# A change to a kernel

A Trainium2 kernel in raw Bass. Each change is traced through the code before it is run; then its result is given, and at the end why.

## The inputs

From the reference program:

~~~python
D_MODEL = 1024
BATCH = 1
SEQ = 256
DEPTH = 2
N_MIXERS = 3
CHUNK = 64
D_FF = 2816
LN_EPS = 1e-5
NORM_EPS = 1e-6
DN_ALPHA = (2 * DEPTH) ** 0.25
DN_BETA = (8 * DEPTH) ** -0.25
GLA_HEADS = 4
GLA_DK = D_MODEL // (2 * GLA_HEADS)
GLA_DV = D_MODEL // GLA_HEADS
GLA_KEY = GLA_HEADS * GLA_DK
GLA_VAL = GLA_HEADS * GLA_DV
GLA_RANK = 16
GLA_TAU = 16.0
GLA_SPLITS = (GLA_KEY, GLA_KEY, GLA_VAL, GLA_VAL, GLA_RANK)
RET_HEADS = 4
RET_DK = D_MODEL // RET_HEADS
RET_DV = 2 * D_MODEL // RET_HEADS
RET_KEY = RET_HEADS * RET_DK
RET_VAL = RET_HEADS * RET_DV
RET_SPLITS = (RET_KEY, RET_KEY, RET_VAL, RET_VAL)
ROPE_BASE = 10000.0
SSD_INNER = 2 * D_MODEL
SSD_HEADDIM = 64
SSD_HEADS = SSD_INNER // SSD_HEADDIM
SSD_GROUPS = 4
SSD_HPG = SSD_HEADS // SSD_GROUPS
SSD_STATE = 128
SSD_CONV = 4
SSD_CONV_DIM = SSD_INNER + 2 * SSD_GROUPS * SSD_STATE
SSD_SPLITS = (SSD_INNER, SSD_CONV_DIM, SSD_HEADS)
N_LAYERS_A = len(range(0, DEPTH, N_MIXERS))
DEPTH_2 = 1
HEAD_DIM = 64
def setup_inputs(seed=0):
    out = dict(first_inputs(seed))
    for name, value in second_inputs(seed + 1).items():
        if name != "x":
            out[name + "_2"] = value
    return out
def setup_inputs(seed=0):
    import zlib
    import numpy as np
    out = dict(_drawn_inputs(seed))
    spreads = {}
    factors = {'gla_b_gate': 5.616,
     'gla_norm_g': 8.0,
     'ret_norm_g': 24.624,
     'b_forget_2': 64.0,
     'ln1_b_2': 2.925,
     'ln2_b_2': 2.869}
    for name, (base, spread) in spreads.items():
        noise = np.random.default_rng([zlib.crc32(name.encode()), seed]).standard_normal(out[name].shape)
        drawn = base * np.exp(spread * noise) if base else spread * noise
        out[name] = __import__('jax').numpy.asarray(drawn.astype(out[name].dtype))
    for name, factor in factors.items():
        out[name] = (out[name] * factor).astype(out[name].dtype)
    return out
~~~

## The kernel

This version passes the check below. Parts that the changes do not touch are left out, as marked.

~~~python
from contextlib import ExitStack
import concourse.bass as bass
import numpy as np
from concourse import mybir
F32 = mybir.dt.float32
F32R = mybir.dt.float32r
U32 = mybir.dt.uint32
ALU = mybir.AluOpType
ACT = mybir.ActivationFunctionType
AX_X = mybir.AxisListType.X
P = 128
D = 1024
TOK = 256
TB = TOK // P
KC = D // P
NCOL = 512
TILE = 2048
POOL_COLS = 1024
# ... lines 19 to 33 left out
LN_EPS, NORM_EPS = 1e-5, 1e-6
# ... lines 35 to 52 left out
LAYER_STARTS = (N_FFN0, N_GLA, N_FFN1, N_FFN2, N_RET, N_FFN3, N_SEC, N_FF2, N_TILES)
def build(nc, io):
    ctx = ExitStack()
    with ctx:
        def sb(name, shape, dt=F32, where=ctx):
            return where.enter_context(nc.sbuf_tensor(name, shape, dt))
        def sem(name):
            return ctx.enter_context(nc.semaphore(name))
# ... lines 61 to 67 stand in the diff
        mv = sb("mean_var", [P, 8, 2])
        rstd = sb("rstd", [P, 8])
        minus_half = sb("minus_half", [P, 8])
        g_bg = sb("gla_b_gate", [P, GLA_HEADS])
        g_ss = sb("gla_sumsq", [P, 8])
        a_pick = sb("att_pick", [P, P], F32R)
        a_bf = sb("att_b_forget", [P, HEADS], F32)
# ... lines 75 to 78 left out
        w_hi = sb("weights_hi", [P, RING, TILE], F32R)
        w_lo = sb("weights_lo", [P, RING, TILE], F32R)
        raw = sb("weights_raw", [P, RING, TILE])
        x_both = sb("operand", [P, KC, 2, TOK], F32R)
        x_hi, x_lo = x_both[:, :, 0, :], x_both[:, :, 1, :]
        xn = sb("normalised", [P, TB, D])
        resid = sb("residual", [P, TB, D])
        ln_rows = sb("ln_rows", [P, 2, D])
        cst = sb("constants", [P, 4, P])
        ident, tri, later_of, ones = (cst[:, i, :] for i in range(4))
        squares = sb("squares", [P, D])
        bank = ctx.enter_context(nc.psum_tensor("psum", [P, 8, NCOL], F32))
        acc = bank[:, 0:4, :]
        work = bank[:, 4:8, :]
        x_turned = xn[:, :, :].rearrange("p b n -> p (b n)")
# ... lines 94 to 102 left out
        with ExitStack() as ph:
            g_qT = sb("gla_qT", [P, GLA_HEADS, TOK], F32, ph)
            g_kT = sb("gla_kT", [P, GLA_HEADS, TOK], F32, ph)
            g_v = sb("gla_v", [P, TB, D], F32, ph)
            g_r = sb("gla_r", [P, TB, D], F32, ph)
# ... lines 108 to 125 left out
        with ExitStack() as ph:
            r_qk = sb("ret_qkT", [P, 2, KC, TOK], F32, ph)
            r_v = sb("ret_v", [P, TB, 2 * D], F32R, ph)
            r_g = sb("ret_g", [P, TB, 2 * D], F32, ph)
# ... lines 130 to 142 left out
            r_sum = r_g[:, 0, 0:D].rearrange("p (j b t) -> p j b t", j=2, b=2)
# ... lines 144 to 146 left out
        with ExitStack() as ph:
# ... lines 148 to 176 left out
            sig = [as_pair(a_q[:, 1]), as_pair(a_k[:, 1]), squares[:, :].rearrange("p (t c) -> p t c", t=TB), a_v[:, 0]]
            gated = a_v[:, 1]
            merged = xn
        weight_loaded = [sem(f"weight_loaded{i}") for i in range(RING)]
        hi_split = sem("hi_split")
        piece_hi = sem("piece_hi")
        piece_split = sem("piece_split")
        lo_split = sem("lo_split")
        weights_used = sem("weights_used")
        pair_free = [sem("pair_free0"), sem("pair_free1")]
        x_loaded, ident_loaded = [sem("x_loaded0"), sem("x_loaded1")], sem("ident_loaded")
        warm_ready = sem("warm_ready")
        chunks_loaded = [sem(f"chunks_loaded{g}") for g in range(KC // 2)]
        quarter_loaded, half_loaded = [sem(f"quarter_loaded{k}") for k in range(3)], sem("half_loaded")
        x_hi_done, x_lo_done = sem("x_hi_done"), sem("x_lo_done")
        first_hi, first_lo = sem("first_hi"), sem("first_lo")
        consts_loaded = sem("consts_loaded")
        acc_ready = sem("acc_ready")
        evacuated, mean_ready = sem("evacuated"), sem("mean_ready")
        first_moment, surplus_ready = sem("first_moment"), sem("surplus_ready")
        var_ready, rstd_ready = sem("var_ready"), sem("rstd_ready")
        xn_ready, resid_ready = sem("xn_ready"), sem("resid_ready")
        rows_loaded = sem("rows_loaded")
        turned, turned_hi, operand_ready = sem("turned"), sem("turned_hi"), sem("operand_ready")
        silu_done, hid_done = sem("silu_done"), sem("hid_done")
        against_lo_copied, gate_summed, up_summed = sem("against_lo_copied"), sem("gate_summed"), sem("up_summed")
        hid_turned, hid_hi_done, hid_ready = sem("hid_turned"), sem("hid_hi_done"), sem("hid_ready")
        half_ready, wide_copied, last_gate_summed = sem("half_ready"), sem("wide_copied"), sem("last_gate_summed")
        dve_step, pool_step, act_step = sem("dve_step"), sem("pool_step"), sem("act_step")
        out_stored = sem("out_stored")
# ... lines 207 to 264 left out
        def _(sp):
            in_parts = lambda n, parts: io["weights"][n].rearrange("p n -> (p n)").rearrange("(k p n) -> k p n", k=parts, p=P)
            first_tile, second_tile = in_parts(0, 4), in_parts(1, 2)
            def load_chunks(g):
                sp.dma_start(x_turned[:, g * NCOL:(g + 1) * NCOL], io["x_turned"][g]).then_inc(chunks_loaded[g], 16)
            def load_quarter(k):
                sp.dma_start(raw[:, 0, k * NCOL:(k + 1) * NCOL], first_tile[k]).then_inc(quarter_loaded[k] if k < 3 else weight_loaded[0], 16)
# ... lines 272 to 278 left out
            sp.dma_start(raw[:, 1, 0:D], second_tile[0]).then_inc(half_loaded, 16)
            load_chunks(3)
            sp.dma_start(raw[:, 1, D:], second_tile[1]).then_inc(weight_loaded[1], 16)
# ... lines 282 to 284 left out
            with sp.Fori(0, rounds) as i:
                for n in range(RING, 2 * RING):
                    src = io["weights"][bass.ds(sp.snap(i * RING + n), 1)].rearrange("a p n -> (a p) n")
                    sp.wait_ge(lo_split, i * RING + (n - RING + 1))
                    sp.dma_start(raw[:, n % RING, :], src).then_inc(weight_loaded[n % RING], 16)
            for n in range(RING * (rounds + 1), N_TILES):
                sp.wait_ge(lo_split, n - RING + 1)
                sp.dma_start(raw[:, n % RING, :], io["weights"][n]).then_inc(weight_loaded[n % RING], 16)
            for tb in range(TB):
                for b in range(2):
                    cols = slice(b * NCOL, (b + 1) * NCOL)
                    sp.wait_ge(xn_ready, 4 * 7 + 2 * tb + b + 1)
                    sp.dma_start(io["out"][tb][:, cols], xn[:, tb, cols]).then_inc(out_stored, 16)
            sp.wait_ge(out_stored, 16 * 2 * TB)
        @block.gpsimd
        def _(pool):
            step = [0]
            def link(ins):
                step[0] += 1
                ins.then_inc(pool_step, 1)
                pool.wait_ge(pool_step, step[0])
            powers = [0]
            def inverse_root(out, n, var=None, scale=1.0, eps=0.0):
                powers[0] += 1
                pool.wait_ge(var_ready, powers[0])
# ... lines 310 to 317 stand in the diff
                pool.wait_ge(piece_hi, ln)
                nc.gpsimd.tensor_tensor(w_lo[:, s, 0:POOL_COLS], raw[:, s, 0:POOL_COLS], w_hi[:, s, 0:POOL_COLS].bitcast(F32),
                                        ALU.subtract).then_inc(piece_split, 1)
            def load_rows(ln):
                for j in range(2):
                    pool.dma_start(ln_rows[:, j, :], io["ln_rows"][2 * (ln - 1) + j:2 * (ln - 1) + j + 1, :]
                                   .to_broadcast([P, D])).then_inc(rows_loaded, 16)
            def residual(tb, alpha):
                nc.gpsimd.tensor_scalar(resid[:, tb, :], xn[:, tb, :], alpha, 0.0, ALU.mult, ALU.add).then_inc(resid_ready, 1)
            def layer_norm(ln):
                for tb in range(TB):
                    inverse_root(ln_rstd[:, tb:tb + 1], 1)
# ... lines 330 to 338 left out
            for tb in range(TB):
                pool.wait_ge(lo_split, 4 * tb + 8)
                pool.dma_start(xn[:, tb, :], io["x"][tb]).then_inc(x_loaded[tb], 16)
# ... lines 342 to 352 left out
            for u in range(4):
                for j in range(2):
# ... lines 355 to 358 left out
                    nc.gpsimd.tensor_tensor(qk[:, 0, :], by_cos[:, 0, :], by_sin[:, 1, :], ALU.subtract)
                    nc.gpsimd.tensor_tensor(qk[:, 1, :], by_sin[:, 0, :], by_cos[:, 1, :], ALU.add).then_inc(rope_done, 1)
            pool.wait_ge(ret_loaded, 32)
            def head_gain(h):
                pool.wait_ge(unit_copied, 3 + h)
                for tb in range(TB):
                    cols = slice(h * RET_DV, (h + 1) * RET_DV)
                    last = nc.gpsimd.tensor_tensor(r_g[:, tb, cols], r_g[:, tb, cols], r_gain, ALU.mult)
# ... lines 367 to 375 left out
            for br in range(2):
                for g, (tb, heads) in enumerate(groups):
                    pool.wait_ge(weight_ready, 3 * br + g + 1)
                    for h in heads:
                        p = a_p[:, h, block_cols(tb)]
                        last = nc.gpsimd.tensor_scalar(p, p, a_sum[:, tb, h:h + 1], 0.0, ALU.mult, ALU.add)
# ... lines 382 to 385 left out
        def _(act):
            step = [0]
            def link(ins):
                step[0] += 1
                ins.then_inc(act_step, 1)
                act.wait_ge(act_step, step[0])
            def split_hi(n, i=0, first_piece=False):
# ... lines 393 to 398 left out
                if first_piece:
                    nc.scalar.activation(w_hi[:, s, 0:POOL_COLS], raw[:, s, 0:POOL_COLS], ACT.Copy).then_inc(piece_hi, 1)
                whole = slice(POOL_COLS if first_piece else 0, 2 * D)
                nc.scalar.activation(w_hi[:, s, whole], raw[:, s, whole], ACT.Copy).then_inc(hi_split, 1)
# ... lines 403 to 408 left out
                    act.wait_ge(turned, turns[what] + 2 * tb + b + 1)
                    nc.scalar.activation(x_hi[:, 4 * b:4 * b + 4, tb * P:(tb + 1) * P],
                                         banks[:, b, :].rearrange("p (c t) -> p c t", c=4),
                                         ACT.Copy).then_inc(turned_hi, 1)
            def layer_norm(ln, end):
                for tb in range(TB):
                    act.wait_ge(mean_ready, 2 * (ln - 1) + tb + 1)
# ... lines 416 to 422 stand in the diff
                    act.wait_ge(surplus_ready, 2 * (ln - 1) + tb + 1)
                    nc.scalar.activation(ln_rstd[:, tb:tb + 1], moment[:, tb, 3:4], ACT.Identity, bias=moment[:, tb, 1:2],
                                         scale=-1.0).then_inc(var_ready, 1)
                    if ln == 8:
                        continue
                    if tb == 0 and ln != 2:
                        split_hi(end)
                    if tb == 0 and ln == 2:
                        split_hi(end + 1, first_piece=True)
                    if tb == 1:
                        split_hi(end + 2)
                    rows_hi(f"ln{ln}", tb, block_acc(tb))
                    if tb == 0 and ln != 2:
                        split_hi(end + 1, first_piece=True)
# ... lines 437 to 476 left out
            def against_lo_half(what, half, n, banks, out, scale=1.0):
# ... lines 478 to 481 left out
                nc.scalar.activation(out, against_lo(banks), ACT.Copy, scale=scale).then_inc(wide_copied, 1)
            def unit(n, u, out, func=ACT.Copy, scale=1.0):
# ... lines 484 to 486 left out
                ins = nc.scalar.activation(out, src, func, scale=scale)
                ins.then_inc(pair_free[u % 2], 1)
                split_hi(n + 4)
            def quarter_hi_first(n, k):
                cols = slice(k * NCOL, (k + 1) * NCOL)
                act.wait_ge((half_loaded if k < 2 else weight_loaded[1]) if n else quarter_loaded[k] if k < 3 else weight_loaded[0], 16)
                nc.scalar.activation(w_hi[:, n, cols], raw[:, n, cols], ACT.Copy).then_inc(first_hi if k < 3 else hi_split, 1)
# ... lines 494 to 519 left out
            link(nc.scalar.activation(g_t[:, :, :], g_t[:, :, :], ACT.Exp))
            nc.scalar.activation(g_t[:, :, :], g_t[:, :, :], ACT.Ln, bias=1.0).then_inc(ln1p_ready, 1)
            unit(n + 4, 2, as_pair(g_qT[:, :, :]), scale=GLA_DK ** -0.5)
            act.wait_ge(cum_ready, 1)
            nc.scalar.activation(k_far, k_far, ACT.Exp, scale=1.0 / GLA_TAU)
            nc.scalar.activation(q_far, g_cum[:, :, P:TOK], ACT.Exp, scale=1.0 / GLA_TAU)
            nc.scalar.activation(g_up[:, :, :], g_mid[:, :, :], ACT.Exp, scale=1.0 / GLA_TAU)
            nc.scalar.activation(g_dn[:, :, :], g_mid[:, :, :], ACT.Exp, scale=-1.0 / GLA_TAU).then_inc(exp_ready, 1)
# ... lines 528 to 531 left out
            def gained_hi(tb, b):
                act.wait_ge(turned, turns["gla"] + 2 * b + tb + 1)
                for half in range(2):
                    last = nc.scalar.activation(x_hi[:, 4 * b + half:4 * b + 4:2, tb * P:(tb + 1) * P],
                                                pairs[b][:, tb, :].rearrange("p (c t) -> p c t", c=4)[:, half::2, :],
                                                ACT.Copy, scale=g_gain[:, half:half + 1])
                last.then_inc(turned_hi, 1)
            def gate_copied(u):
                act.wait_ge(pair_free[u % 2], u // 2 + 1)
                act.sem_inc(unit_copied, 1)
            def square_sums(tb):
                for h in range(GLA_HEADS):
                    act.wait_ge(gla_o, 2 * tb + h // 2 + 1)
                    src = acc[:, 2 * tb + h // 2, (h % 2) * GLA_DV:(h % 2 + 1) * GLA_DV]
                    link(nc.scalar.activation(g_junk[:, :], src, ACT.Square,
                                              accum_out=g_ss[:, 4 * tb + h:4 * tb + h + 1]))
                act.sem_inc(var_ready, 1)
# ... lines 549 to 582 left out
            act.dma_start(r_gain, io["ret_gain"].to_broadcast([P, RET_DV])).then_inc(ret_loaded, 16)
# ... lines 584 to 593 left out
            for u in range(8, 12):
# ... lines 595 to 600 left out
                act.sem_inc(unit_copied, 1)
# ... lines 602 to 613 left out
            act.dma_start(a_bf[:, :], io["b_forget"].to_broadcast([P, HEADS])).then_inc(att_loaded, 16)
            layer_norm(6, N_SEC)
            n = N_SEC
            def part(u, out, scale=1.0, mid=None):
# ... lines 618 to 621 left out
                nc.scalar.activation(out, pairs[u % 2], ACT.Copy, scale=scale).then_inc(pair_free[u % 2], 1)
            def halves(u, banks, out, scale=1.0, mid=None, late=None):
# ... lines 624 to 636 left out
            def copy_sums():
                act.wait_ge(cum_f, 1)
                nc.scalar.activation(a_c[:, :, :], acc[:, 1, 0:TB * HEADS].rearrange("p (t h) -> p t h", t=TB), ACT.Copy)
                nc.scalar.activation(a_cT[:, 0, :], acc[0:HEAD_DIM + HEADS, 0, 0:TOK], ACT.Copy, scale=-1.0).then_inc(cT_copied, 1)
            def softmax_exp(br, g):
                tb, heads = groups[g]
                act.wait_ge(max_ready, 3 * br + g + 1)
                for h in heads:
                    ins = nc.scalar.activation(a_p[:, h, block_cols(tb)], a_p[:, h, block_cols(tb)], ACT.Exp,
                                               bias=a_max[:, 1, tb, h:h + 1], accum_out=a_sum[:, tb, h:h + 1])
# ... lines 647 to 654 left out
            def stick_abs(r):
                rows = slice(4 * r, 4 * r + 4)
                act.wait_ge(sb_masked, r + 1)
                link(nc.scalar.activation(a_pt[:, rows, :], a_p[:, rows, :], ACT.Abs))
            def stick_small(r):
                rows = slice(4 * r, 4 * r + 4)
                link(nc.scalar.activation(a_pt[:, rows, :], a_pt[:, rows, :], ACT.Exp, scale=-1.0))
            def stick_ln(r):
                rows = slice(4 * r, 4 * r + 4)
                nc.scalar.activation(a_pt[:, rows, :], a_pt[:, rows, :], ACT.Ln, bias=1.0).then_inc(sb_ln, 1)
# ... lines 665 to 673 left out
            def gate(j):
# ... lines 675 to 682 left out
                act.sem_inc(sig_done, 1)
# ... lines 684 to 698 left out
            halves(1, (pairs[1], pairs[0]), a_qi[:, 0:4, :], mid=copy_small)
            split_hi(n + 6)
            act.wait_ge(lf_in, 1)
            link(nc.scalar.activation(a_lf[:, 1], a_lf[:, 1], ACT.Exp))
            nc.scalar.activation(a_lf[:, 1], a_lf[:, 1], ACT.Ln, bias=1.0).then_inc(lf_ln, 1)
            halves(2, (pairs[1], pairs[0]), a_qi[:, 4:8, :], mid=lambda: relu_dots(0), late=lambda: relu_dots(1))
# ... lines 705 to 719 left out
            halves(8, pairs, a_q[:, 0], HEAD_DIM ** -0.5)
            split_hi(n + 20)
            pt_copy(0, (0, 2))
            halves(9, pairs, a_k[:, 0], mid=lambda: pt_copy(0, (4, 6)))
# ... lines 724 to 801 left out
        def _(dve):
            step = [0]
            def mark(ins):
                step[0] += 1
                ins.then_inc(dve_step, 1)
                return step[0]
            def link(ins):
                dve.wait_ge(dve_step, mark(ins))
            def split_lo(n, i=0):
# ... lines 811 to 813 left out
                dve.wait_ge(hi_split, i * RING + (n + 1))
                nc.vector.tensor_tensor(w_lo[:, s, :], raw[:, s, :], w_hi[:, s, :].bitcast(F32),
                                        ALU.subtract).then_inc(lo_split, 1)
            def turn_lo(what, hi, lo, banks, swap=0):
                for b in banks:
                    dve.wait_ge(turned_hi, turns[what] + b + 1)
                    pair = lambda t: t[:, 2 * b:2 * b + 2, :]
                    nc.vector.tensor_tensor(pair(lo), two(work[:, (b + swap) % 4, :]), pair(hi).bitcast(F32),
                                            ALU.subtract).then_inc(operand_ready, 1)
            def rows_lo(what, tb, banks, which=(0, 1)):
                for b in which:
                    dve.wait_ge(turned_hi, turns[what] + 2 * tb + b + 1)
                    part = lambda t: t[:, 4 * b:4 * b + 4, tb * P:(tb + 1) * P]
                    nc.vector.tensor_tensor(part(x_lo), banks[:, b, :].rearrange("p (c t) -> p c t", c=4),
                                            part(x_hi).bitcast(F32), ALU.subtract).then_inc(operand_ready, 1)
# ... lines 829 to 847 stand in the diff
                    for b in range(2):
                        if (ln, tb, b) != (8, 1, 0):
                            evacuate(tb, b)
                        if held and (tb, b) == (1, 0):
                            rows_lo("ln2", 0, block_acc(0), (0,))
                    dve.wait_ge(evacuated, 4 * (ln - 1) + 2 * tb + 2)
                    sums = [row_sum[:, 2 * tb + b:2 * tb + b + 1] for b in range(2)]
                    gap = moment[:, tb, 2:3]
# ... lines 856 to 897 stand in the diff
                        if not held or tb == 1:
                            rows_lo(f"ln{ln}", tb, block_acc(tb), (0,))
                        if tb == 1:
                            split_lo(end + 2)
                        if not held or tb == 1:
                            rows_lo(f"ln{ln}", tb, block_acc(tb), (1,))
            count = [0]
            def sum_half(what, half, banks, out, scale=1.0):
                dve.wait_ge(wide_copied, copied_value(what, half))
                return nc.vector.scalar_tensor_tensor(out=out, in0=against_hi(banks), scalar=scale, in1=out, op0=ALU.mult, op1=ALU.add)
            def ffn(n0, f):
                j0 = f * FFN_STEPS
                def hidden(j, up, i=0):
                    dve.wait_ge(silu_done, i * 3 + j + 1)
                    nc.vector.tensor_tensor(hid[:, 0:2, :], silu_g[:, :, :], up, ALU.mult).then_inc(hid_done, 1)
                def hidden_lo(j, slot, src, i=0):
                    dve.wait_ge(hid_hi_done, i * 3 + j + 1)
                    nc.vector.tensor_tensor(hid_lo[:, 2 * slot:2 * slot + 2, :], src,
                                            hid_hi[:, 2 * slot:2 * slot + 2, :].bitcast(F32),
                                            ALU.subtract).then_inc(hid_ready, 1)
# ... lines 918 to 930 left out
                def summed_step(j, i=0):
# ... lines 932 to 935 left out
                    for part, (at, banks) in enumerate(halves_of(j)):
                        dve.wait_ge(against_lo_copied, i * 6 + 2 * summed_before(f, j) + part + 1)
                        nc.vector.tensor_tensor(gate_up[:, at:at + 2, :], against_hi(banks), gate_up[:, at:at + 2, :],
                                                ALU.add).then_inc(up_summed if at else gate_summed, 1)
# ... lines 940 to 950 left out
            def quarter_lo_first(n, k):
                cols = slice(k * NCOL, (k + 1) * NCOL)
                dve.wait_ge(first_hi if k < 3 else hi_split, 3 * n + k + 1 if k < 3 else n + 1)
                nc.vector.tensor_tensor(w_lo[:, n, cols], raw[:, n, cols], w_hi[:, n, cols].bitcast(F32),
                                        ALU.subtract).then_inc(first_lo if k < 3 else lo_split, 1)
            def x_lo_first(g):
                dve.wait_ge(x_hi_done, g + 1)
                part = lambda t: t[:, 2 * g:2 * g + 2, :]
                nc.vector.tensor_tensor(part(x_lo), part(x_raw), part(x_hi).bitcast(F32), ALU.subtract).then_inc(x_lo_done, 1)
            nc.vector.memset(squares[:, 0:P], 1.0).then_inc(warm_ready, 1)
# ... lines 961 to 971 left out
            def tail_lo(lo, whole, hi, count):
                dve.wait_ge(tail_hi_done, count)
                nc.vector.tensor_tensor(lo[:, :, :], whole[:, :, :], hi[:, :, :].bitcast(F32), ALU.subtract).then_inc(tail_ready, 1)
# ... lines 975 to 977 left out
            nc.vector.tensor_tensor(second(g_tail_parts[:, :, :]), second(g_tail[:, :, :]), second(g_tail_parts[:, :, :]).bitcast(F32),
                                    ALU.subtract).then_inc(tail_ready, 1)
            split_lo(n + 3)
            split_lo(n + 4)
            link(nc.vector.memset(g_s[:, 0:TB, :, :], 0.0))
            split_lo(n + 5)
            dve.wait_ge(z_ready, 1)
            for h in range(GLA_HEADS):
                last = nc.vector.tensor_scalar(g_z[:, h, :], acc[:, h, 0:TOK], g_bg[:, h:h + 1], None, ALU.add)
            link(last)
            nc.vector.scalar_tensor_tensor(out=g_t[:, :, :], in0=g_z[:, :, :], scalar=-1.0, in1=g_z[:, :, :],
                                           op0=ALU.mult, op1=ALU.min).then_inc(naz_ready, 1)
            split_lo(n + 6)
            dve.wait_ge(ln1p_ready, 1)
            link(nc.vector.scalar_tensor_tensor(out=g_z[:, :, :], in0=g_z[:, :, :], scalar=0.0, in1=g_t[:, :, :],
                                                op0=ALU.min, op1=ALU.subtract))
            for h in range(GLA_HEADS):
                last = nc.vector.tensor_tensor_scan(g_cum[:, h, :], block_keep, g_z[:, h, :], 0.0, ALU.mult, ALU.add)
            link(last)
            cum_b = g_cum[:, :, :].rearrange("p h (b t) -> p (h b) t", t=P)
            nc.vector.tensor_tensor(k_far, g_cum[:, :, P - 1:P].to_broadcast([P, GLA_HEADS, P]), g_cum[:, :, 0:P], ALU.subtract)
            nc.vector.tensor_tensor(g_mid[:, :, :].rearrange("p h (b t) -> p (h b) t", t=P), cum_b,
                                    cum_b[:, :, CHUNK - 1:CHUNK].to_broadcast([P, TB * GLA_HEADS, P]),
                                    ALU.subtract).then_inc(cum_ready, 1)
# ... lines 1002 to 1006 left out
            nc.vector.tensor_tensor(k_far, g_kT[:, :, 0:P], k_far, ALU.mult)
            nc.vector.tensor_tensor(q_far, g_qT[:, :, P:TOK], q_far, ALU.mult)
            nc.vector.tensor_tensor(g_up[:, :, :], g_qT[:, :, :], g_up[:, :, :], ALU.mult)
            nc.vector.tensor_tensor(g_dn[:, :, :], g_kT[:, :, :], g_dn[:, :, :], ALU.mult).then_inc(dec_ready, 1)
# ... lines 1011 to 1016 left out
            def gated_output(tb):
# ... lines 1018 to 1021 left out
                for h in range(2, 4):
                    cols, src, root = head(h)
                    last = nc.vector.tensor_scalar(g_v[:, tb, cols], src, root, None, ALU.mult)
                mark(last)
                dve.wait_ge(unit_copied, 1)
                for h in range(2):
                    cols, src, root = head(h)
                    last = nc.vector.scalar_tensor_tensor(out=g_v[:, tb, cols], in0=src, scalar=root, in1=g_r[:, tb, cols],
                                                          op0=ALU.mult, op1=ALU.mult)
                last.then_inc(mixed, 1)
            def gated_rest():
                dve.wait_ge(dve_step, step[0])
                dve.wait_ge(unit_copied, 2)
                for tb in range(TB):
                    cols = slice(2 * GLA_DV, 4 * GLA_DV)
                    nc.vector.tensor_tensor(g_v[:, tb, cols], g_v[:, tb, cols], g_r[:, tb, cols], ALU.mult).then_inc(mixed, 1)
            def gained_lo(tb, b):
                dve.wait_ge(turned_hi, turns["gla"] + 2 * b + tb + 1)
                for half in range(2):
                    part = lambda t: t[:, 4 * b + half:4 * b + 4:2, tb * P:(tb + 1) * P]
                    last = nc.vector.scalar_tensor_tensor(
                        out=part(x_lo), in0=pairs[b][:, tb, :].rearrange("p (c t) -> p c t", c=4)[:, half::2, :],
                        scalar=g_gain[:, half:half + 1], in1=part(x_hi).bitcast(F32), op0=ALU.mult, op1=ALU.subtract)
# ... lines 1045 to 1063 left out
            def values_lo(u, copied):
                dve.wait_ge(pair_free[u % 2], copied)
                cols = slice(max(u - 4, 0) * NCOL, (max(u - 4, 0) + 1) * NCOL)
                nc.vector.tensor_tensor(v_lo[:, :, cols], pairs[u % 2], r_v[:, :, cols].bitcast(F32), ALU.subtract).then_inc(v_split, 1)
# ... lines 1068 to 1086 left out
            for u in range(5, 8):
# ... lines 1088 to 1091 left out
                if u == 6:
                    dve.wait_ge(rs_hi, 1)
                    nc.vector.tensor_tensor(s_lo, r_s, s_hi.bitcast(F32), ALU.subtract).then_inc(rs_split, 1)
                if u == 5:
                    for h in range(RET_HEADS):
                        dve.wait_ge(rs_ready, h + 1)
                        nc.vector.tensor_tensor(r_s[:, h, :], acc[:, h, 0:CAUSAL], decay[:, h, :],
                                                ALU.mult).then_inc(rs_decayed, 1)
# ... lines 1100 to 1108 left out
            def normed_output(tb):
# ... lines 1110 to 1117 left out
                dve.sem_inc(ret_normed, 1)
            def gated_head(h):
                dve.wait_ge(gate_ready, h + 1)
                cols = slice(h * RET_DV, (h + 1) * RET_DV)
                nc.vector.tensor_tensor(r_o[:, :, cols], r_o[:, :, cols], r_g[:, :, cols], ALU.mult).then_inc(mixed, 1)
            def quarter_lo(h):
                for b in range(2):
                    c = 4 * h + 2 * b
                    dve.wait_ge(turned_hi, turns["ret"] + 2 * h + b + 1)
                    nc.vector.tensor_tensor(r_lo[:, c:c + 2, :], two(quarter_pair[h][:, b, :]), ret_hi(c).bitcast(F32),
                                            ALU.subtract).then_inc(operand_ready, 1)
# ... lines 1129 to 1157 left out
            def index_scores(p):
# ... lines 1159 to 1172 left out
                dve.sem_inc(dots_used, 1)
# ... lines 1174 to 1178 left out
            def logits(br, g):
# ... lines 1180 to 1188 left out
                for h in heads:
                    b, i = h % 2, (h - heads[0]) // 2
                    src = acc[:, 2 * ((g + br) % 2) + b, i * width:(i + 1) * width]
                    last = nc.vector.tensor_tensor_reduce(
                        out=a_p[:, h, cols], in0=src, in1=a_p[:, h, cols] if br == 0 else causal[:, cols],
                        scale=1.0, scalar=-3.4e38, op0=ALU.add, op1=ALU.max, accum_out=a_max[:, 0, tb, h:h + 1])
                link(last)
                hs = slice(heads[0], heads[-1] + 1)
                if br == 0:
                    nc.vector.tensor_scalar(a_max[:, 1, tb, hs], a_max[:, 0, tb, hs], -1.0, None, ALU.mult).then_inc(max_ready, 1)
# ... lines 1199 to 1201 left out
                nc.vector.tensor_tensor(a_max[:, 1, tb, hs], a_c[:, tb, hs], a_max[:, 0, tb, hs], ALU.subtract).then_inc(max_ready, 1)
# ... lines 1203 to 1211 left out
            def out_lo(br):
                dve.wait_ge(o_hi_done, br + 1)
                part = lambda t: as_pair(t[:, 4 * br:4 * br + 4, :])
                nc.vector.tensor_tensor(part(a_ol), acc[:, 0:2, :], part(a_oh).bitcast(F32), ALU.subtract).then_inc(o_done, 1)
            strict4 = a_strict[:, :].rearrange("p (h c) -> p h c", h=1).to_broadcast([P, 4, CAUSAL])
            z = acc[:, 0:4, 0:CAUSAL]
            def stick_mask(r):
                dve.wait_ge(sb_z, r + 1)
                nc.vector.tensor_tensor(a_p[:, 4 * r:4 * r + 4, :], z, strict4, ALU.add).then_inc(sb_masked, 1)
# ... lines 1221 to 1225 left out
            def stick_logs(r):
                rows = slice(4 * r, 4 * r + 4)
                nc.vector.tensor_tensor(a_p[:, rows, :], a_pt[:, rows, :], a_p[:, rows, :], ALU.subtract).then_inc(sb_l, 1)
            def stick_lo(r):
                dve.wait_ge(sb_hi, r + 1)
                rows = slice(4 * r, 4 * r + 4)
                nc.vector.tensor_tensor(l_lo[:, rows, :], a_p[:, rows, :], l_hi[:, :, :].bitcast(F32), ALU.subtract).then_inc(sb_lo, 1)
            def stick_sum(r):
                dve.wait_ge(sb_later, r + 1)
                rows = slice(4 * r, 4 * r + 4)
                nc.vector.tensor_tensor(a_p[:, rows, :], a_pt[:, rows, :], z, ALU.add).then_inc(sb_t, 1)
            def gate_product(j):
# ... lines 1238 to 1243 left out
                dve.sem_inc(up_used, 1)
                dve.sem_inc(pair_free[u % 2], 1)
                if b:
                    link(nc.vector.tensor_tensor(dst, dst, gated, ALU.add))
                if b == 2:
                    dve.sem_inc(merged_ready, 1)
            tail_lo(a_tail_lo, a_tail, a_tail_hi, 2)
            def halves(u, half, out, scale=1.0):
                order = (1, 0) if u < 8 else (0, 1)
                sum_half(f"sec{u}", half, pairs[order[half]], out[:, 2 * half:2 * half + 2, :], scale).then_inc(pair_free[order[half]], 1)
# ... lines 1254 to 1259 left out
            nc.vector.scalar_tensor_tensor(out=a_lf[:, 1], in0=a_lf[:, 0], scalar=-1.0, in1=a_lf[:, 0],
                                           op0=ALU.mult, op1=ALU.min).then_inc(lf_in, 1)
# ... lines 1262 to 1285 left out
            nc.vector.scalar_tensor_tensor(out=a_cT[:, 1, :], in0=acc[0:HEAD_DIM + HEADS, 0, 0:TOK], scalar=-1.0,
                                           in1=a_cT[:, 0, :].bitcast(F32), op0=ALU.mult, op1=ALU.subtract).then_inc(cT_split, 1)
# ... lines 1288 to 1370 left out
            def square(j, up, i=0):
                dve.wait_ge(silu_done, i * 3 + j + 1)
                nc.vector.tensor_tensor(as_pair(hid[:, :, :]), as_pair(hid[:, :, :]), up, ALU.mult).then_inc(hid_done, 1)
            def summed_square(s, i=0):
                for part, (at, banks) in enumerate(wide_halves(s)):
                    dve.wait_ge(against_lo_copied, i * 6 + 2 * (summed_before(4, 1) + s - 1) + part + 1)
                    nc.vector.tensor_tensor(gate_up[:, at:at + 2, :], against_hi(banks), gate_up[:, at:at + 2, :],
                                            ALU.add).then_inc(up_summed if at else gate_summed, 1)
# ... lines 1379 to 1381 left out
                nc.vector.scalar_tensor_tensor(out=hid[:, :, :], in0=gate_up[:, :, :], scalar=0.0, in1=gate_up[:, :, :],
                                               op0=ALU.max, op1=ALU.mult).then_inc(hid_done, 1)
            def hidden2_lo(j, slot, src, i=0):
                dve.wait_ge(hid_hi_done, i * 3 + j + 1)
                part = lambda t: as_pair(t[:, 4 * slot:4 * slot + 4, :])
                nc.vector.tensor_tensor(part(hid_lo), src, part(hid_hi).bitcast(F32), ALU.subtract).then_inc(hid_ready, 1)
# ... lines 1388 to 1406 left out
        def _(pe):
# ... lines 1408 to 1426 left out
            def first_unit(n, out, what, turn_second):
                for tb in range(TB):
                    t = slice(tb * P, (tb + 1) * P)
                    for s in range(2):
                        slot = slot_of(n + s)
                        chunks = [(4 * s + k, slice(k * NCOL, (k + 1) * NCOL)) for k in range(4)]
                        def hi_by_hi():
                            pe.wait_ge(hi_split, n + s + 1)
# ... lines 1435 to 1444 left out
                        def hi_by_lo(last):
                            pe.wait_ge(lo_split, n + s + 1)
# ... lines 1447 to 1463 left out
            def tokens_unit(n, out, i=0, between={}):
                for s in range(2):
                    slot = slot_of(n + s)
                    pe.wait_ge(lo_split, i + (n + s + 1))
# ... lines 1468 to 1477 left out
            def features_unit(n, out, i=0, between={}):
                for s in range(2):
                    slot = slot_of(n + s)
                    pe.wait_ge(lo_split, i + (n + s + 1))
# ... lines 1482 to 1490 left out
            def features_both(n, banks, i=0, between=None):
                for s in range(2):
# ... lines 1493 to 1496 left out
                    pe.wait_ge(hi_split, i + (n + s + 1))
# ... lines 1498 to 1500 left out
                    pe.wait_ge(lo_split, i + (n + s + 1))
# ... lines 1502 to 1505 left out
            def features_halves(n, banks, before, what, plain_second=False, between={}):
                for half in range(2):
                    before[half]()
                    plain = half and plain_second
                    for s in range(2):
# ... lines 1511 to 1519 left out
                        else:
                            if not half:
                                pe.wait_ge(hi_split, n + s + 1)
# ... lines 1523 to 1527 left out
                            if not half:
                                pe.wait_ge(lo_split, n + s + 1)
# ... lines 1530 to 1536 left out
            def first_down(n, chunks, blocks, summed):
                slot = slot_of(n)
                pe.wait_ge(lo_split, n + 1)
# ... lines 1540 to 1549 left out
            def down(n, h_hi, h_lo, chunks, first, final, i=0, ready=None):
                slot = slot_of(n)
                pe.wait_ge(lo_split, i + (n + 1))
# ... lines 1553 to 1562 left out
            def block_product(n, ready, value, chunks, first=False, final=None, hooks={}):
                tiles = len(chunks) // 2
                for tb in range(TB):
# ... lines 1566 to 1570 left out
                    for j, (s, k, half) in enumerate(order):
                        slot = slot_of(n + s)
                        if j == 0 or s > max(at[0] for at in order[:j]):
                            pe.wait_ge(lo_split, n + s + 1)
# ... lines 1575 to 1631 left out
            def opening_unit(out):
# ... lines 1633 to 1637 left out
                def hi_by_hi(n, k):
                    pe.wait_ge(x_hi_done, 2 * n + k // 2 + 1)
                    pe.wait_ge(first_hi if k < 3 else hi_split, 3 * n + k + 1 if k < 3 else n + 1)
# ... lines 1641 to 1644 left out
                def hi_by_lo(n, k):
                    pe.wait_ge(first_lo if k < 3 else lo_split, 3 * n + k + 1 if k < 3 else n + 1)
# ... lines 1647 to 1899 left out
            def merge_unit(j, between={}):
# ... lines 1901 to 1908 left out
                pe.wait_ge(lo_split, m + 1)
# ... lines 1910 to 2055 left out
def _constants():
# ... lines 2057 to 2066 left out
    for h in range(RET_HEADS):
        gap = t[None, :] - t[:, None]
# ... lines 2069 to 2071 left out
    gap = np.concatenate([i[:, None] - i[None, :], P + i[:, None] - t[None, :]], 1)
    before = np.where(np.concatenate([i[:, None] < t[None, :], i[:, None] < i[None, :]], 1), 0.0, NEG)
# ... lines 2074 to 2110 left out
~~~

## The check

Each version is built for the chip and then run in the instruction-level simulator with its race detector on. The run must end, and the outputs must be finite and agree with the reference within bounds. A version can fail by a data race, a semaphore race, a deadlock, NaN or inf, wrong values, a read of memory that it has not written, or a refusal by the build. The simulator fills memory that was never written with NaN and refuses most reads of bytes that still belong to an earlier tile.

## Change 1, to the kernel above

~~~diff
--- before.py
+++ after.py
@@ -61,7 +61,6 @@
         row_sum = sb("row_sum", [P, 2 * TB])
         minus_mean = sb("minus_mean", [P, TB])
         scaled_mean = sb("scaled_mean", [P, TB, 2])
-        mean_shift = sb("mean_shift", [P, 2])
         moment = sb("moment", [P, TB, 4])
         ln_rstd = sb("ln_rstd", [P, TB])
         stats = sb("stats", [P, 8, 6])
@@ -310,8 +309,6 @@
                 if var is not None:
                     link(nc.gpsimd.tensor_scalar(out, var, scale, eps, ALU.mult, ALU.add))
                 nc.gpsimd.tensor_tensor(out, out, minus_half[:, 0:n], ALU.pow).then_inc(rstd_ready, 1)
-            nc.gpsimd.memset(mean_shift[:, 0:1], (LN_EPS / NCOL) ** 0.5)
-            nc.gpsimd.memset(mean_shift[:, 1:2], 0.0)
             link(nc.gpsimd.memset(minus_half[:, :], -0.5))
             def split_lo_piece(n, ln):
                 s = slot_of(n)
@@ -416,7 +413,7 @@
                     for b in range(2):
                         cols = slice(b * NCOL, (b + 1) * NCOL)
                         act.wait_ge(evacuated, 4 * (ln - 1) + 2 * tb + b + 1)
-                        link(nc.scalar.activation(squares[:, cols], xn[:, tb, cols], ACT.Square, bias=scaled_mean[:, tb, b:b + 1],
+                        link(nc.scalar.activation(squares[:, cols], acc[:, 2 * tb + b, :], ACT.Square, bias=scaled_mean[:, tb, b:b + 1],
                                                   scale=D ** -0.5, accum_out=moment[:, tb, b:b + 1]))
                         if b == 0:
                             act.sem_inc(first_moment, 1)
@@ -829,19 +826,18 @@
             def layer_norm(ln, end, scale):
                 dve.wait_ge(rows_loaded, 32 * ln)
                 def evacuate(tb, b):
-                    cols = slice(b * NCOL, (b + 1) * NCOL)
+                    cols, sums = slice(b * NCOL, (b + 1) * NCOL), row_sum[:, 2 * tb + b:2 * tb + b + 1]
                     if (tb, b) == (1, 1):
                         dve.wait_ge(weights_used, end)
                     else:
                         dve.wait_ge(acc_ready, 3 * (ln - 1) + 2 * tb + b + 1)
                     nc.vector.scalar_tensor_tensor(
-                        out=xn[:, tb, cols], in0=acc[:, 2 * tb + b, :], scalar=scale, in1=resid[:, tb, cols],
-                        op0=ALU.mult, op1=ALU.add, accum_out=row_sum[:, 2 * tb + b:2 * tb + b + 1]).then_inc(evacuated, 1)
+                        out=acc[:, 2 * tb + b, :], in0=acc[:, 2 * tb + b, :], scalar=scale, in1=resid[:, tb, cols],
+                        op0=ALU.mult, op1=ALU.add, accum_out=sums).then_inc(evacuated, 1)
                     if b == 0:
                         dve.wait_ge(evacuated, 4 * (ln - 1) + 2 * tb + 1)
-                        nc.vector.scalar_tensor_tensor(
-                            out=scaled_mean[:, tb, :], in0=row_sum[:, 2 * tb:2 * tb + 1].to_broadcast([P, 2]), scalar=-2 * D ** -1.5,
-                            in1=mean_shift[:, :], op0=ALU.mult, op1=ALU.add).then_inc(mean_ready, 1)
+                        nc.vector.tensor_scalar(scaled_mean[:, tb, 0:1], sums, -2 * D ** -1.5, (LN_EPS / NCOL) ** 0.5, ALU.mult, ALU.add)
+                        nc.vector.tensor_scalar(scaled_mean[:, tb, 1:2], sums, -2 * D ** -1.5, None, ALU.mult).then_inc(mean_ready, 1)
                 for tb in range(TB):
                     dve.wait_ge(resid_ready, 2 * (ln - 1) + tb + 1)
                     held = ln == 2
@@ -856,42 +852,38 @@
                     nc.vector.tensor_scalar(gap, sums[1], sums[0], 1.0 / D, ALU.subtract, ALU.mult)
                     link(nc.vector.tensor_scalar(minus_mean[:, tb:tb + 1], sums[0], sums[1], -1.0 / D, ALU.add, ALU.mult))
                     dve.wait_ge(first_moment, 2 * (ln - 1) + tb + 1)
-                    nc.vector.scalar_tensor_tensor(out=moment[:, tb, 3:4], in0=gap, scalar=gap, in1=moment[:, tb, 0:1],
-                                                   op0=ALU.mult, op1=ALU.subtract).then_inc(surplus_ready, 1)
-                    halves = [slice(b * NCOL, (b + 1) * NCOL) for b in range(2)]
-                    def centre(cols):
-                        link(nc.vector.scalar_tensor_tensor(
-                            out=resid[:, tb, cols], in0=xn[:, tb, cols], scalar=minus_mean[:, tb:tb + 1],
-                            in1=ln_rows[:, 0, cols], op0=ALU.add, op1=ALU.mult))
-                    def normalise(cols):
+                    nc.vector.tensor_scalar(moment[:, tb, 3:4], gap, gap, moment[:, tb, 0:1], ALU.mult, ALU.subtract).then_inc(surplus_ready, 1)
+                    def centre(b):
+                        return mark(nc.vector.scalar_tensor_tensor(
+                            out=acc[:, 2 * tb + b, :], in0=acc[:, 2 * tb + b, :], scalar=minus_mean[:, tb:tb + 1],
+                            in1=ln_rows[:, 0, b * NCOL:(b + 1) * NCOL], op0=ALU.add, op1=ALU.mult))
+                    def normalise(b):
+                        cols = slice(b * NCOL, (b + 1) * NCOL)
                         nc.vector.scalar_tensor_tensor(
-                            out=xn[:, tb, cols], in0=resid[:, tb, cols], scalar=ln_rstd[:, tb:tb + 1],
+                            out=xn[:, tb, cols], in0=acc[:, 2 * tb + b, :], scalar=ln_rstd[:, tb:tb + 1],
                             in1=ln_rows[:, 1, cols], op0=ALU.mult, op1=ALU.add).then_inc(xn_ready, 1)
-                    apart = ln < 8 and tb == 1
                     def split_lo_rest(cols):
                         s = slot_of(end + 1)
                         return nc.vector.tensor_tensor(w_lo[:, s, cols], raw[:, s, cols], w_hi[:, s, cols].bitcast(F32), ALU.subtract)
                     if held and tb == 1:
                         dve.wait_ge(hi_split, end + 2)
                         split_lo_rest(slice(POOL_COLS, POOL_COLS + NCOL))
-                    centre(halves[0] if apart else slice(0, D))
+                    centre(0)
                     if held and tb == 1:
                         rows_lo("ln2", 0, block_acc(0), (1,))
-                    elif ln < 8 and tb == 1:
-                        dve.wait_ge(hi_split, end + 2)
-                        split_lo_rest(slice(POOL_COLS, POOL_COLS + NCOL))
+                    centred = centre(1)
                     if ln == 8 and tb == 0:
                         dve.wait_ge(resid_ready, 2 * ln)
                         evacuate(1, 0)
                     count[0] += 1
                     dve.wait_ge(rstd_ready, count[0])
-                    normalise(halves[0])
+                    dve.wait_ge(dve_step, centred)
+                    normalise(0)
                     if ln < 8 and tb == 1:
+                        dve.wait_ge(hi_split, end + 2)
                         dve.wait_ge(piece_split, ln)
-                        split_lo_rest(slice(POOL_COLS + NCOL, TILE)).then_inc(lo_split, 1)
-                    if apart:
-                        centre(halves[1])
-                    normalise(halves[1])
+                        split_lo_rest(slice(POOL_COLS + (NCOL if held else 0), TILE)).then_inc(lo_split, 1)
+                    normalise(1)
                     if ln < 8:
                         if tb == 0 and ln != 2:
                             split_lo(end)
~~~

### Trace

1. The hunks, in order.
 - SBUF: `mean_shift` ([P, 2]) is removed.
 - Pool: the two `mean_shift` memsets are removed; `link(memset(minus_half))` stays.
 - ACT `layer_norm`: the Square input changes from `xn[:, tb, cols]` to PSUM bank `acc[:, 2 * tb + b, :]`.
 - DVE `evacuate`: the output goes back into bank 2tb+b instead of `xn`. `scaled_mean` is written by two `tensor_scalar` calls, the second incrementing `mean_ready`.
 - DVE: `moment[:, tb, 3:4]` is computed by `tensor_scalar` with two pointer scalars.
 - DVE: `centre(b)` works in place on bank 2tb+b. `normalise(b)` reads that bank and writes `xn`. `dve.wait_ge(dve_step, centred)` is added before `normalise(0)`. The w_lo remainder is moved and resized.

2. Does anything still read `mean_shift`? The only printed reader was the old `scaled_mean` instruction, which is replaced. Column 0 was row_sum·(−2·D^−1.5) + sqrt(LN_EPS/NCOL), and column 1 the same with 0.0 added. The two new instructions give exactly those values. `sums` in `evacuate` is column 2tb+0 when b = 0, the same column as before. The retained `evacuated` wait of 4(ln−1)+2tb+1 covers its accumulator output. `mean_ready` still rises once per tb, on the second, later instruction of a FIFO engine. Values and counts agree.

3. Is the surplus formula unchanged? The old one was (gap·gap) − moment0. The new one, `tensor_scalar(…, gap, gap, moment[:, tb, 0:1], mult, subtract)`, gives gap·gap − moment0. Both pointer scalars are F32, so they have the same dtype, as the Trainium skill's VectorE page requires of a pair. `gap` is written one instruction before the linked `minus_mean`, so an intervening operation and a wait separate it from its read. This closes.

4. Are the PSUM operands legal? `evacuate`, `centre` and `normalise` each have one PSUM tensor input; the other tensor input is `resid` or `ln_rows` in SBUF. The output is F32, so the 4-byte write rule is met. ACT may read PSUM. Each access is 512 fp32, which is one bank. The build has no visible reason to refuse.

5. Can the PE overwrite a bank too early? The ln transposes are read by `rows_hi(..., block_acc(tb))`, where `banks[:, b, :]` holds chunks 4b..4b+3, the columns of half b. Those are produced by `normalise(b)`, which increments `xn_ready` only after reading bank 2tb+b. The PE lines and the definition of `block_acc` are left out. On the printed lines, a transpose that needs half b cannot start before the last read of bank 2tb+b.

6. Run ln = 1, tb = 0 for the ACT and DVE ordering. DVE: `evacuate(0,0)` writes bank 0 and sets `evacuated` to 1; then it waits for 1 and sets `mean_ready` to 1. `evacuate(0,1)` writes bank 1 and sets `evacuated` to 2. ACT: it waits for `mean_ready` ≥ 1 and `evacuated` ≥ 1, then runs Square on bank 0 under `link`, so it is complete before `act.sem_inc(first_moment, 1)`. Next it waits for `evacuated` ≥ 2 and runs Square on bank 1. The evacuation writes therefore precede both Square reads, and Square of bank 0 may overlap only `evacuate(0,1)`, which is in another bank.

7. Is `centre(0)` ordered after Square of bank 0? DVE executes `dve.wait_ge(first_moment, 2 * (ln - 1) + tb + 1)`, which is 1 here. ACT raises it after the linked first Square. That wait closes `centre(0)`, a write to bank 0.

8. Is `centre(1)` ordered after Square of bank 1? `centre(1)` has `out=acc[:, 2 * tb + b, :]`, which is bank 1. Between the `first_moment` wait and `centre(1)`, at ln = 1 and tb = 0, DVE issues the surplus instruction and `centre(0)` and has no further wait. `first_moment` = 1 was raised under `if b == 0`, before the second Square was issued. The first DVE wait that implies the second Square is `rstd_ready`: ACT's `var_ready` comes after both linked Squares, Pool's power follows it, and then `rstd_ready`. That wait stands after `centred = centre(1)`. So an ACT read of bank 1 and a DVE write of bank 1 have no order between them.

9. Did the old code have this exposure? The old `centre` read `xn` and wrote `resid`, while Square read `xn`: two reads only. `xn` was overwritten by `normalise`, after `rstd_ready`. The in-place move puts a write ahead of the wait that used to protect it.

10. Do other trips add an order? At a middle trip, ln = 2, tb = 1, `rows_lo("ln2", 0, block_acc(0), (1,))` sits between the two centres. It waits on `turned_hi` for the tb = 0 rows, which ACT produces before its tb = 1 Squares, so it says nothing about Square of bank 3. `hi_split` ≥ end + 2 is likewise raised in ACT's tb = 0 pass. At ln = 8, tb = 0 and tb = 1, nothing lies between `centre(0)` and `centre(1)`. The gap is present in all 16 row-block passes.

11. Might timing hide it? The second Square starts at `evacuated` ≥ 2, while DVE does several small operations and a 512-column `centre(0)` first. The Square may often be over in time, but no semaphore says so. If they overlap, the PSUM page of the Trainium skill states that two engines on one bank × quadrant at once raise `PSUM_COLLISION`. The race detector is concerned with order, and order is missing.

12. The remaining places. `normalise(0)` waits for `rstd_ready` and for `dve_step` ≥ `centred`, which covers both in-place centres; `mark` and `link` share one counter, and the ln = 8 `evacuate(1, 0)` between them does not touch it. For ln ≠ 2 the w_lo remainder is columns 1024..2047 in one piece after `hi_split` ≥ end + 2. For ln = 2 it is 1024..1535 first, then 1536..2047. Both end with one `lo_split` increment, and ACT raises the needed `hi_split` in its tb = 0 pass, so no cycle forms. `resid` is no longer overwritten by `centre`, and its reads precede `xn_ready`.

13. Weighing: arithmetic, operand rules, counts and progress hold on the printed lines. The one fault is the unordered pair of ACT Square reading bank 2tb+1 and DVE `centre(1)` writing it, present from the first layer norm on. The forecast is a data race reported on PSUM there, before any output can be compared.

Verdict before the run: it fails with a data race (chance of passing: 6 in 100).

### Result

The version failed with a data race.

~~~text
PsumBankConflict: PSUM bank conflict (core 0): DVE READ(psum) and the earlier Activation READ(psum) both use PSUM bank 1, partitions 0-31, and nothing orders them: the earlier instruction is Activation instruction #91 and engine DVE is only synchronized with Activation instructions through #90.
Prior Instruction I-514 : ACT Activation wait:S[evacuated]>=2 out=[dt.float32@squares_set+512:[[1024, 128], [1, 512]], dt.float32@moment_set+1:[[8, 128], [1, 1]]] in=[dt.float32@psum_set+512:[[4096, 128], [1, 512]], dt.float32@scaled_mean_set+1:[[4, 128], [1, 1]], 0.03125, 0] func=ActivationFunctionType.Square  update:S[act_step]++1
Current Instruction I-2229 : DVE TensorScalarPtr out=[dt.float32@psum_set+512:[[4096, 128], [1, 512]]] in=[dt.float32@psum_set+512:[[4096, 128], [1, 512]], dt.float32@minus_mean_set:[[2, 128], [1, 1]], dt.float32@ln_rows_set+512:[[2048, 128], [1, 512]]] op0=AluOpType.add reverse0=False op1=AluOpType.mult reverse1=False apply_transpose=False is_tensor_scalar_addr=False is_scalar_tensor_tensor=True is_tensor_tensor_scan=False negate_second_output=False  update:S[dve_step]++1
~~~

## Trying a fix

Step 8 found it: Activation #91 (I-514) is the second Square on bank 1; I-2229 is `centre(1)`, synchronised only through #90. DVE needs a signal after that Square. Letting `first_moment` count both Squares supplies it and keeps the surplus early.

~~~diff
--- before.py
+++ after.py
@@ -416,6 +416,5 @@
                         link(nc.scalar.activation(squares[:, cols], acc[:, 2 * tb + b, :], ACT.Square, bias=scaled_mean[:, tb, b:b + 1],
                                                   scale=D ** -0.5, accum_out=moment[:, tb, b:b + 1]))
-                        if b == 0:
-                            act.sem_inc(first_moment, 1)
+                        act.sem_inc(first_moment, 1)
                     act.wait_ge(surplus_ready, 2 * (ln - 1) + tb + 1)
                     nc.scalar.activation(ln_rstd[:, tb:tb + 1], moment[:, tb, 3:4], ACT.Identity, bias=moment[:, tb, 1:2],
@@ -852,5 +851,5 @@
                     nc.vector.tensor_scalar(gap, sums[1], sums[0], 1.0 / D, ALU.subtract, ALU.mult)
                     link(nc.vector.tensor_scalar(minus_mean[:, tb:tb + 1], sums[0], sums[1], -1.0 / D, ALU.add, ALU.mult))
-                    dve.wait_ge(first_moment, 2 * (ln - 1) + tb + 1)
+                    dve.wait_ge(first_moment, 4 * (ln - 1) + 2 * tb + 1)
                     nc.vector.tensor_scalar(moment[:, tb, 3:4], gap, gap, moment[:, tb, 0:1], ALU.mult, ALU.subtract).then_inc(surplus_ready, 1)
                     def centre(b):
@@ -872,4 +871,5 @@
                     if held and tb == 1:
                         rows_lo("ln2", 0, block_acc(0), (1,))
+                    dve.wait_ge(first_moment, 4 * (ln - 1) + 2 * tb + 2)
                     centred = centre(1)
                     if ln == 8 and tb == 0:
~~~

Each linked Square now raises `first_moment`, and each centre waits for its own bank's Square. The second Square needs only `evacuated`, so no cycle forms; the uncounted second increment follows the counted first. Two risks remain: a left-out user of `first_moment` would see doubled counts, and the in-place banks may expose an unordered PE access that this fault hid. Both look unlikely on the printed lines. Chance of passing: 85 in 100.

The patched version passed the check.

The pass confirms that the doubled `first_moment` counts order each centre after its bank's Square, and that no hidden fault shows in the simulator; the patched version was not run on a chip. It cures the fault. It gives up the overlap of the second Square with `centre(1)`, which was the fault. At ln = 8, tb = 0 the new wait also stands before `evacuate(1, 0)`, which writes bank 2 and so could safely have overlapped that Square. "The second Square needs only `evacuated`" is too narrow: `mean_ready` and the first Square's link also stand before it, without making a cycle.

## Why change 1 failed

The deciding rule is in the message and in the Trainium skill's PSUM page: no two engines may access one bank and quadrant at once, reads included. Before the change both instructions read `xn` in SBUF, where that rule does not apply, and `normalise` overwrote `xn` only after `rstd_ready`. Such reads raise `PSUM_COLLISION` and mostly return wrong data, so a chip run would be harmed wherever the two overlap (not run).

The trace in hindsight. The forecast before the run was right, for the right cause. Step 8 decided it.
Step 6 is false in "may overlap only `evacuate(0,1)`": the `gap` and `minus_mean` instructions also come before DVE's `first_moment` wait, so Square of bank 0 may overlap them too. They touch SBUF, so the finding stands.
Steps 8 and 9 set the fault on DVE's write; the message reports DVE's read by the same instruction, which alone suffices in PSUM.
Step 5 rested on left-out PE lines and `block_acc`. The result settles the doubt of step 8, at ln = 1, tb = 0. Because the patched version keeps the change's operand forms and passes, the operand, count and progress doubts of steps 2 to 5 and 12 also close for the simulator.

To carry over. When operands shared by two engines move from SBUF into a PSUM bank, check each pair of accesses by different engines to the same bank and quadrant, reads against reads included, for an order that makes the later access wait until the earlier one is complete. A count raised after another bank's access, before the earlier access of the pair is issued, does not give that order.
